# Modulation column sums by PE transpose and a Vector reduction, and a new order of the x1 normalisation and first MLP weight splits around the end of the mixer

A Trainium2 kernel in raw Bass, reviewed for correctness before it was run.

## The reference

~~~python
import jax, jax.numpy as jnp
from jax import lax
import numpy as np
D_MODEL = 2048
BATCH = 1
SEQ = 512
DEPTH = 1
D_MIX = D_MODEL
D_LRU = D_MIX // 2
N_LRU_BLOCKS = 16
LRU_BLOCK = D_LRU // N_LRU_BLOCKS
CONV_WIDTH = 4
LRU_C = 8.0
D_ATT = D_MIX - D_LRU
ATT_HEAD_DIM = 128
N_ATT_HEADS = D_ATT // ATT_HEAD_DIM
Q_BLOCK = 128
D_FF = 4 * D_MODEL
N_MOD = 6
EPS = 1e-6
D_IN_PROJ = 2 * D_LRU + 3 * D_ATT + N_ATT_HEADS
kernel_name = "hymba_rglru_fox_sandwich_adaln"
def rms_norm(x, g):
    xf = x.astype(jnp.float32)
    y = xf * lax.rsqrt(jnp.mean(jnp.square(xf), axis=-1, keepdims=True) + EPS)
    return (y * g.astype(jnp.float32)).astype(x.dtype)
def modulate(h, shift, scale):
    return h * (1 + scale[:, None, :]) + shift[:, None, :]
def causal_depthwise_conv(u, w, b):
    C = u.shape[-1]
    out = lax.conv_general_dilated(
        u, w[:, None, :], window_strides=(1,), padding=[(CONV_WIDTH - 1, 0)],
        dimension_numbers=("NWC", "WIO", "NWC"), feature_group_count=C)
    return out + b
def rg_lru(xc, w_rg, b_rg, w_ig, b_ig, lam):
    B, S, C = xc.shape
    xb = xc.reshape(B, S, N_LRU_BLOCKS, LRU_BLOCK)
    r = jax.nn.sigmoid(jnp.einsum("bsni,nij->bsnj", xb, w_rg).reshape(B, S, C) + b_rg)
    i = jax.nn.sigmoid(jnp.einsum("bsni,nij->bsnj", xb, w_ig).reshape(B, S, C) + b_ig)
    log_a = -LRU_C * r.astype(jnp.float32) * jax.nn.softplus(-lam.astype(jnp.float32))
    a = jnp.exp(log_a)
    mult = jnp.sqrt(-jnp.expm1(2.0 * log_a))
    bx = mult * (i * xc).astype(jnp.float32)
    def combine(left, right):
        a1, b1 = left
        a2, b2 = right
        return a1 * a2, a2 * b1 + b2
    _, h = lax.associative_scan(combine, (a, bx), axis=1)
    return h.astype(xc.dtype)
def fox_attention(q, k, v, log_f):
    B, S, H, Dh = q.shape
    n_blocks = S // Q_BLOCK
    F = jnp.cumsum(log_f, axis=1).transpose(0, 2, 1)
    qb = q.reshape(B, n_blocks, Q_BLOCK, H, Dh).transpose(1, 0, 2, 3, 4)
    Fq = F.reshape(B, H, n_blocks, Q_BLOCK).transpose(2, 0, 1, 3)
    key_pos = jnp.arange(S)
    scale = Dh ** -0.5
    def attend_block(args):
        qi, Fi, blk = args
        s = jnp.einsum("bqhd,bkhd->bhqk", qi, k, preferred_element_type=jnp.float32) * scale
        bias = Fi[..., :, None] - F[..., None, :]
        q_pos = blk * Q_BLOCK + jnp.arange(Q_BLOCK)
        causal = key_pos[None, :] <= q_pos[:, None]
        logits = jnp.where(causal, s + bias, -jnp.inf)
        p = jax.nn.softmax(logits, axis=-1)
        return jnp.einsum("bhqk,bkhd->bqhd", p.astype(v.dtype), v)
    out = lax.map(attend_block, (qb, Fq, jnp.arange(n_blocks)))
    return out.transpose(1, 0, 2, 3, 4).reshape(B, S, H, Dh)
def setup_inputs(seed: int = 0) -> dict:
    key = jax.random.key(seed)
    ks = jax.random.split(key, 24)
    L, D = DEPTH, D_MODEL
    nrm = jax.random.normal
    def gain(k, n):
        return 1.0 + 0.05 * nrm(k, (L, n), jnp.float32)
    a0 = jax.random.uniform(ks[12], (L, D_LRU), jnp.float32, minval=0.9, maxval=0.999)
    return {
        "x": nrm(ks[0], (BATCH, SEQ, D), jnp.float32),
        "c": nrm(ks[1], (BATCH, D), jnp.float32),
        "w_ada": 0.5 * nrm(ks[2], (L, D, N_MOD * D), jnp.float32) * D ** -0.5,
        "b_ada": 0.01 * nrm(ks[3], (L, N_MOD * D), jnp.float32),
        "g_pre_mix": gain(ks[4], D),
        "g_post_mix": gain(ks[5], D),
        "g_pre_mlp": gain(ks[6], D),
        "g_post_mlp": gain(ks[7], D),
        "w_in": nrm(ks[8], (L, D, D_IN_PROJ), jnp.float32) * D ** -0.5,
        "conv_w": nrm(ks[9], (L, CONV_WIDTH, D_LRU), jnp.float32) * CONV_WIDTH ** -0.5,
        "conv_b": 0.01 * nrm(ks[10], (L, D_LRU), jnp.float32),
        "w_rg": nrm(ks[11], (L, N_LRU_BLOCKS, LRU_BLOCK, LRU_BLOCK), jnp.float32) * LRU_BLOCK ** -0.5,
        "b_rg": 0.01 * nrm(ks[13], (L, D_LRU), jnp.float32),
        "w_ig": nrm(ks[14], (L, N_LRU_BLOCKS, LRU_BLOCK, LRU_BLOCK), jnp.float32) * LRU_BLOCK ** -0.5,
        "b_ig": 0.01 * nrm(ks[15], (L, D_LRU), jnp.float32),
        "lru_lambda": jnp.log(a0) - jnp.log1p(-a0),
        "b_forget": jax.random.uniform(ks[16], (L, N_ATT_HEADS), jnp.float32, minval=1.0, maxval=4.0),
        "g_lru_out": gain(ks[17], D_LRU),
        "g_att_out": gain(ks[18], D_ATT),
        "w_out": nrm(ks[19], (L, D_MIX, D), jnp.float32) * D_MIX ** -0.5,
        "w_ff1": nrm(ks[20], (L, D, D_FF), jnp.float32) * D ** -0.5,
        "w_ff2": nrm(ks[21], (L, D_FF, D), jnp.float32) * D_FF ** -0.5,
    }
def reference(x, c, w_ada, b_ada, g_pre_mix, g_post_mix, g_pre_mlp, g_post_mlp, w_in, conv_w, conv_b,
              w_rg, b_rg, w_ig, b_ig, lru_lambda, b_forget, g_lru_out, g_att_out, w_out, w_ff1, w_ff2):
    B, S, _ = x.shape
    c_act = jax.nn.silu(c)
    split_at = [D_LRU, 2 * D_LRU, 2 * D_LRU + D_ATT, 2 * D_LRU + 2 * D_ATT, 2 * D_LRU + 3 * D_ATT]
    for l in range(DEPTH):
        mod = c_act @ w_ada[l] + b_ada[l]
        sh1, sc1, gt1, sh2, sc2, gt2 = jnp.split(mod, N_MOD, axis=-1)
        h = modulate(rms_norm(x, g_pre_mix[l]), sh1, sc1)
        proj = h @ w_in[l]
        u_lru, u_gate, q, k, v, f_logit = jnp.split(proj, split_at, axis=-1)
        xc = causal_depthwise_conv(u_lru, conv_w[l], conv_b[l])
        y_lru = rg_lru(xc, w_rg[l], b_rg[l], w_ig[l], b_ig[l], lru_lambda[l]) * jax.nn.gelu(u_gate)
        q = q.reshape(B, S, N_ATT_HEADS, ATT_HEAD_DIM)
        k = k.reshape(B, S, N_ATT_HEADS, ATT_HEAD_DIM)
        v = v.reshape(B, S, N_ATT_HEADS, ATT_HEAD_DIM)
        log_f = jax.nn.log_sigmoid((f_logit + b_forget[l]).astype(jnp.float32))
        y_att = fox_attention(q, k, v, log_f).reshape(B, S, D_ATT)
        y = jnp.concatenate([rms_norm(y_lru, g_lru_out[l]), rms_norm(y_att, g_att_out[l])], axis=-1) @ w_out[l]
        x = x + gt1[:, None, :] * rms_norm(y, g_post_mix[l])
        h = modulate(rms_norm(x, g_pre_mlp[l]), sh2, sc2)
        y = jnp.square(jax.nn.relu(h @ w_ff1[l])) @ w_ff2[l]
        x = x + gt2[:, None, :] * rms_norm(y, g_post_mlp[l])
    return x
_drawn_inputs = setup_inputs
def setup_inputs(seed=0):
    import zlib
    import numpy as np
    out = dict(_drawn_inputs(seed))
    spreads = {}
    factors = {'b_ada': 3.546,
     'g_pre_mix': 3.179,
     'g_post_mix': 3.594,
     'g_pre_mlp': 3.634,
     'g_post_mlp': 3.89,
     'conv_b': 8.0,
     'b_rg': 57.955,
     'b_ig': 48.554,
     'g_lru_out': 5.506,
     'g_att_out': 5.555}
    for name, (base, spread) in spreads.items():
        noise = np.random.default_rng([zlib.crc32(name.encode()), seed]).standard_normal(out[name].shape)
        drawn = base * np.exp(spread * noise) if base else spread * noise
        out[name] = __import__('jax').numpy.asarray(drawn.astype(out[name].dtype))
    for name, factor in factors.items():
        out[name] = (out[name] * factor).astype(out[name].dtype)
    return out
~~~

## The kernel before

This version passed the check below.

Parts that the change does not touch are left out, as marked.

~~~python
from contextlib import ExitStack
import concourse.bass as bass
from concourse import mybir
F32 = mybir.dt.float32
F32R = mybir.dt.float32r
ALU = mybir.AluOpType
ACT = mybir.ActivationFunctionType
AX = mybir.AxisListType.X
P = 128
EPS = 1e-6
LRU_C = 8.0
MASKED = -1e30
RING = 4
COLS = 512
LAG = 3
def hybrid_layer(nc, x, c, w_ada, b_ada, g_pre_mix, g_post_mix, g_pre_mlp, g_post_mlp, w_in, conv_w, conv_b,
                 w_rg, b_rg, w_ig, b_ig, lru_lambda, b_forget, g_lru_out, g_att_out, w_out, w_ff1, w_ff2, out):
    S, D = x.shape[1], x.shape[2]
    D_LRU, D_ATT, D_FF = conv_b.shape[1], g_att_out.shape[1], w_ff1.shape[2]
    HEADS = b_forget.shape[1]
    DH = D_ATT // HEADS
    CW = conv_w.shape[1]
    LB = w_rg.shape[2]
    KT = D // P
    NT = S // P
    CT = D_LRU // P
    CHUNKS = 8
    FT = D_FF // CHUNKS // P
# ... lines 29 to 32 left out
    U_LAST = 2 * KT // 2
    U_PROJ = U_LAST + 2
    U_ATT = U_PROJ + 8 * 8
    U_OUT = U_ATT + HEADS
    U_MLP = U_OUT + 24
    PER_CHUNK = 32
    U_LOOP = U_MLP + PER_CHUNK
    REST = [(2, 0), (0, 1), (1, 1), (2, 1), (3, 0), (3, 1)]
# ... lines 41 to 54 left out
    POS_LOOP = len(stream)
    assert len(ada_pos) == 16 * 8 and PER_CHUNK % RING == 0
    COLUMNS_AT = {1: 6, 2: 4, 3: 4, 4: 4, 5: 4, 6: 4, 7: 2}
    ADA_COL = [base * D + g * COLS for base in (4, 3, 2, 5) for g in range(4)]
# ... lines 59 to 69 left out
    with ExitStack() as ctx:
        def sb(name, shape, dt=F32):
            return ctx.enter_context(nc.sbuf_tensor(name, shape, dt))
        def sem(name):
            return ctx.enter_context(nc.semaphore(name))
        def overlay(*specs):
            with ExitStack() as phase:
                return [phase.enter_context(nc.sbuf_tensor(n, s, d)) for n, s, d in specs]
        raw = sb("raw", [P, RING, 2 * COLS])
        w_hi = sb("w_hi", [P, RING, 2 * COLS], F32R)
        w_lo = sb("w_lo", [P, RING, 2 * COLS], F32R)
        ident = sb("ident", [P, P])
        ones = sb("ones", [P, P])
        causal = sb("causal", [P, P])
        vrow = sb("vrow", [P, P])
        vcol = sb("vcol", [P, 112])
        acc = sb("acc", [P, 2, COLS])
        acc_init = sb("acc_init", [P, COLS])
        g_row = sb("g_row", [P, COLS])
        ssq = sb("ssq", [P, COLS])
        cc = sb("cc", [P, 4, KT])
        A1, S1, A2, S2 = (sb(n, [P, KT]) for n in ("A1", "S1", "A2", "S2"))
        stat = sb("stat", [P, 96])
        lam = sb("lam", [P, 8, CT])
        wf_raw = sb("wf_raw", [P, KT, HEADS])
        bf = sb("bf", [HEADS, 1])
        eps = sb("eps", [P, 1])
        G_PRE_MIX, G_PRE_MLP, CONVW, CONVB, B_RG, B_IG, LAMBDA, G_LRU, G_ATT = 0, 16, 32, 64, 72, 80, 88, 96, 104
        h_hi, x_tok, gst0, xnT, gst1, junk = overlay(
            ("h_hi", [P, KT, COLS], F32R), ("x_tok", [P, NT, D], F32), ("gst0", [P, 8, 2, 256], F32),
            ("xnT", [P, KT, COLS], F32), ("gst1", [P, 8, 2, 256], F32), ("junk", [P, D], F32))
        _, h_lo, hs, rg, ig, ut, wrg, wig, a_sq, sq = overlay(
            ("pad2", [P, KT, COLS], F32), ("h_lo", [P, KT, COLS], F32R), ("hs", [P, CT, COLS], F32),
            ("rg", [P, CT, COLS], F32), ("ig", [P, CT, COLS], F32), ("ut", [P, CT, COLS], F32),
            ("wrg", [P, CT, P], F32), ("wig", [P, CT, P], F32), ("a_sq", [P, 2, COLS], F32), ("sq", [P, COLS], F32))
        yl_hi, yl_lo, ya_hi, ya_lo, yacc, qT, kT, vv, LP, PT, nF, nFm = overlay(
            ("yl_hi", [P, CT, COLS], F32R), ("yl_lo", [P, CT, COLS], F32R), ("ya_hi", [P, HEADS, COLS], F32R),
            ("ya_lo", [P, HEADS, COLS], F32R), ("yacc", [P, NT, 2, COLS], F32), ("qT", [P, HEADS, S], F32),
            ("kT", [P, HEADS, S], F32), ("vv", [P, NT, D_ATT], F32), ("LP", [P, 1280], F32), ("PT", [P, 1280], F32),
            ("nF", [P, 2, S], F32), ("nFm", [P, S], F32))
        _, x1T = overlay(("pad7", [P, KT, COLS], F32), ("x1T", [P, KT, COLS], F32))
        *_, wf_hi, wf_lo = overlay(("pad3", [P, 128 * 256], F32), ("wf_hi", [P, KT, P], F32R), ("wf_lo", [P, KT, P], F32R))
        _, xr, yg, G1, xr2, x1diag, junk2 = overlay(
            ("pad4", [P, 64 * 256], F32), ("xr", [P, 2, D], F32), ("yg", [P, NT, D], F32), ("G1", [P, D], F32),
            ("xr2", [P, D], F32), ("x1diag", [P, NT, P], F32), ("junk2", [P, D], F32))
        x1r, _, u_hi, _, u_lo, G2, rt, u_full_t, junk3 = overlay(
            ("x1r", [P, NT, D], F32), ("pad5", [P, 32 * 256], F32), ("u_hi", [P, FT, COLS], F32R),
            ("pad6", [P, 32 * 256], F32), ("u_lo", [P, FT, COLS], F32R), ("G2", [P, D], F32),
            ("rt", [P, 2, COLS], F32), ("u_full_t", [P, COLS], F32), ("junk3", [P, COLS], F32))
        gst = [(gst0, gst1)[q // 2][:, q % 2 * 4:q % 2 * 4 + 4] for q in range(4)]
        y2 = yg
        banks = [ctx.enter_context(nc.psum_tensor(f"bank{b}", [P, COLS], F32)) for b in range(8)]
        SET_P, SET_Q = banks[:4], banks[4:]
        f_scr = nc.dram_tensor("f_scratch", [HEADS, S], F32, kind="Internal").ap()
        x1_scr = nc.dram_tensor("x1_scratch", [S, D], F32, kind="Internal").ap()
# ... lines 125 to 171 left out
        XS, XR, RL, RA, YS, YR, X1S, X1R_, FS, FR, NM, ES = 0, 4, 8, 12, 16, 32, 40, 44, 48, 64, 72, 80
        def col(base, i=0, n=1):
            return vcol[:, base + i:base + i + n]
        block = ctx.enter_context(nc.Block())
        SCORE_AT = {3: (banks[4], 0), 2: (banks[5], 0), 0: (banks[5], 3 * P), 1: (banks[6], 0)}
        LP_AT = [0, P, 3 * P, 6 * P]
        PT_PSUM = {0: (banks[4], 0), 1: (banks[5], 0), 3: (banks[5], 3 * P), 2: (banks[6], 0)}
        PT_AT = {0: 0, 1: 4 * P, 3: 7 * P, 2: 8 * P}
        GATE2_AFTER = (12, 18, 21, 26)
        @block.sync
        def _(sp):
# ... lines 183 to 254 left out
            def chunk(ck):
                for j in range(PER_CHUNK):
                    slot, _ = chunk_raw(1, j)
                    sp.wait_ge(lo_ready, ck * PER_CHUNK + (U_MLP + j - RING - 7))
                    sp.dma_start(raw[:, slot].rearrange("p (k n) -> p k n", k=2), mlp_source(ck, j)).then_inc(raw_in[slot], 16)
            with sp.Fori(1, CHUNKS - 1) as ck:
# ... lines 261 to 269 left out
        def _(pe):
# ... lines 271 to 280 left out
                    b, cols = bank_of[m], slice(m * P, (m + 1) * P)
                    pe.matmul(b[:, :], lo[:, cols], act_hi[:, kt, :], start=(kt == 0), stop=False)
                    pe.matmul(b[:, :], hi[:, cols], act_lo[:, kt, :], start=False, stop=False)
                    last = pe.matmul(b[:, :], hi[:, cols], act_hi[:, kt, :], start=False, stop=(kt == n_kt - 1))
                return last
            def token_major(bank_of, w, act_hi, act_lo, kt, n_kt, tiles=range(NT)):
                hi, lo = w
                for t in tiles:
                    b, tok = bank_of[t], slice(t * P, (t + 1) * P)
                    pe.matmul(b[:, :], act_lo[:, kt, tok], hi, start=(kt == 0), stop=False)
                    pe.matmul(b[:, :], act_hi[:, kt, tok], lo, start=False, stop=False)
                    last = pe.matmul(b[:, :], act_hi[:, kt, tok], hi, start=False, stop=(kt == n_kt - 1))
                return last
            def sums_ready(m):
                if m < 8:
                    pe.wait_ge(gst_used, 4 * (m + 1))
                else:
                    pe.wait_ge(ada_used, 8 * (m - 7))
            def column_job(m, bank):
                sums_ready(m)
                for b in range(4):
                    last = pe.matmul(bank[:, b:b + 1], acc[:, m % 2, b * P:(b + 1) * P], ones[:, 0:1], start=True, stop=True)
                last.then_inc(acc_read, 1)
            def row_job(m, bank):
                sums_ready(m)
                pe.matmul(bank[:, :], ones[:, :], acc[:, m % 2, :], start=True, stop=True).then_inc(acc_read, 1)
            def stats_job(bank):
                for t in range(NT):
                    last = pe.matmul(bank[:, t:t + 1], ssq[:, t * P:(t + 1) * P], ones[:, 0:1], start=True, stop=True)
                last.then_inc(row_done, 1)
            pe.wait_ge(const_ready, 1)
            for t in range(NT):
                pe.wait_ge(x_scaled, t + 1)
                if t >= 2:
                    pe.wait_ge(xt_copied, 4 * (t - 1))
                for kt in range(KT):
                    last = pe.transpose(banks[4 * (t % 2) + kt // 4][:, kt % 4 * P:(kt % 4 + 1) * P],
                                        x_tok[:, t, kt * P:(kt + 1) * P], ident[:, :])
                    if kt % 4 == 3:
                        last.then_inc(xt_done, 1)
            pe.wait_ge(const_ready, 2)
            pe.wait_ge(vec_in, 16 * 9)
            pe.wait_ge(xt_copied, KT)
            pe.transpose(banks[7][:, 0:112], vrow[0:112, :], ident[0:112, 0:112]).then_inc(vec_turned, 1)
            pe.wait_ge(vcol_ready, 1)
            column_job(0, banks[7])
            for j in range(8):
                for n, group, blocks in ((2 * j, SET_P, range(4)), (2 * j + 1, SET_Q, range(3))):
# ... lines 329 to 333 left out
                    if n == 2 * j and j + 1 < 8:
                        pe.wait_ge(mod_read, j + 1)
                        column_job(j + 1, banks[7])
            pe.wait_ge(mod_read, 8)
            for n in (U_LAST, U_LAST + 1):
                unit_ready(n)
# ... lines 340 to 342 left out
            def gates(ch):
# ... lines 344 to 349 left out
                pe.matmul(banks[b][:, :], wrg[:, ch, :], hs[:, ch, :], start=True, stop=True)
                pe.matmul(banks[b + 1][:, :], wig[:, ch, :], hs[:, ch, :], start=True, stop=True).then_inc(z_done, 1)
            def scores(h):
                if h == 0:
                    pe.wait_ge(q_copied, HEADS)
                    pe.wait_ge(k_copied, HEADS)
                    pe.wait_ge(v_copied, 4)
                    pe.wait_ge(mod_read, 8 + 7)
                else:
                    pe.wait_ge(pt_copied, 3 * h)
# ... lines 360 to 365 left out
            GATES_AFTER = {U_PROJ: [0], U_PROJ + 1: [1], U_PROJ + 2: [2], U_PROJ + 3: [3], U_PROJ + 5: [4, 5], U_PROJ + 7: [6, 7]}
            pe.wait_ge(gw_in, 64)
            for gi in range(8):
                bank_of = (SET_P, SET_Q)[gi % 2]
                other = (SET_Q, SET_P)[gi % 2][0]
                if gi >= 2:
                    pe.wait_ge(mod_read, 8 + gi - 1)
                if gi == 0:
                    pe.wait_ge(u_copied, 4)
# ... lines 375 to 426 left out
            def weigh_values(h):
                pe.wait_ge(pt_copied, 3 * (h + 1))
                if h == 0:
                    pe.wait_ge(v_copied, 8)
                    pe.wait_ge(mod_read, 8 + 8)
                else:
                    pe.wait_ge(ya_lo_ready, h)
# ... lines 434 to 499 left out
            for t in range(NT):
                pe.wait_ge(x1diag_ready, t + 1)
                if t == 0:
                    pe.wait_ge(half_copied, 16)
# ... lines 504 to 572 left out
        def _(act):
# ... lines 574 to 587 left out
            def row_rms(t):
                act.wait_ge(x_in[t], 16)
                if t:
                    act.wait_ge(x_ssq, t)
                act.activation(junk[:, :], x_tok[:, t], ACT.Square, accum_out=stat[:, XS + t:XS + t + 1]).then_inc(x_ssq, 1)
                act.wait_ge(x_ssq, t + 1)
                act.activation(stat[:, XR + t:XR + t + 1], stat[:, XS + t:XS + t + 1], ACT.Sqrt, bias=eps[:, :],
# ... lines 595 to 619 left out
            for j in range(8):
                hi_part(2 * j)
                hi_part(2 * j + 1)
                act.wait_ge(mod_read, j + 1)
                for kt in (2 * j, 2 * j + 1):
                    act.activation(h_hi[:, kt, :], xnT[:, kt, :], ACT.Identity, bias=S1[:, kt:kt + 1],
                                   scale=A1[:, kt:kt + 1]).then_inc(h_hi_ready, 1)
            def copy_u(ch):
                act.activation(ut[:, ch, :], banks[ch][:, :], ACT.Copy).then_inc(u_copied, 1)
            def sigmoids(ch):
                act.wait_ge(z_done, ch + 1)
                b = 4 + 2 * (ch % 2)
                act.activation(rg[:, ch, :], banks[b][:, :], ACT.Sigmoid, bias=col(B_RG, ch)).then_inc(sig_done, 1)
                act.activation(ig[:, ch, :], banks[b + 1][:, :], ACT.Sigmoid, bias=col(B_IG, ch)).then_inc(sig_done, 1)
            def decay(ch):
                act.wait_ge(kp_ready, 1)
# ... lines 636 to 648 left out
            def exps(h):
                for e, i in enumerate((1, 0, 2, 3)):
                    act.wait_ge(neg_max, 4 * h + e + 1)
                    n_keys = (i + 1) * P
                    act.activation(LP[:, LP_AT[i]:LP_AT[i] + n_keys], LP[:, LP_AT[i]:LP_AT[i] + n_keys], ACT.Exp,
                                   bias=stat[:, NM + i:NM + i + 1], accum_out=stat[:, ES + i:ES + i + 1]).then_inc(exp_done, 1)
            for n in range(U_LAST, U_ATT + LAG):
                hi_part(n)
                if n == U_ATT:
                    exps(0)
                if n == U_ATT + 1:
                    act.wait_ge(unit_used, U_ATT - 4)
                    for ch in range(CT):
                        act.activation(yl_hi[:, ch, :], hs[:, ch, :], ACT.Copy, scale=col(G_LRU, ch)).then_inc(yl_hi_ready, 1)
                done = n - LAG + 1
                if done == U_LAST:
# ... lines 665 to 706 left out
                if e == 7 * 8 + 1:
                    act.wait_ge(row_done, 1)
                    act.activation(stat[:, RL:RL + NT], banks[2][:, 0:NT], ACT.Sqrt, bias=eps[:, :], scale=1.0 / D_LRU).then_inc(row_std, 1)
                for gi in (6, 7):
                    if done == U_PROJ + 8 * (gi + 1):
# ... lines 712 to 723 left out
            def head_out(h):
# ... lines 725 to 727 left out
                act.activation(g_row[:, :], banks[7][:, :], ACT.Square).then_inc(ya_sq, 1)
                act.activation(ya_hi[:, h, :], banks[7][:, :], ACT.Copy, scale=col(G_ATT, h)).then_inc(ya_hi_ready, 1)
            def copy_half(bank_of, dst):
                for t in range(NT):
                    act.activation(dst(t), bank_of[t][:, :], ACT.Copy, scale=stat[:, RL + t:RL + t + 1]).then_inc(half_copied, 1)
            act.wait_ge(row_ready, 1)
            for h in range(HEADS):
# ... lines 735 to 745 left out
            def square_y(r, t):
# ... lines 747 to 750 left out
                act.activation(junk2[:, 0:COLS], yg[:, t, g * COLS:(g + 1) * COLS], ACT.Square,
                               accum_out=stat[:, YS + 4 * t + g:YS + 4 * t + g + 1]).then_inc(y_sq, 1)
            def mix_evacuation(r):
                g, half = REST[r]
# ... lines 755 to 761 left out
            for n in range(U_OUT + LAG, U_MLP):
                hi_part(n)
                done = n - LAG + 1 - U_OUT
                if done == 3:
                    act.wait_ge(row_done, 2)
                    act.activation(stat[:, RA:RA + NT], banks[4][:, 0:NT], ACT.Sqrt, bias=eps[:, :], scale=1.0 / D_ATT).then_inc(row_std, 1)
                if done and done % 4 == 0:
                    mix_evacuation(done // 4 - 1)
# ... lines 770 to 773 left out
                               scale=1.0 / D).then_inc(mix_std, 1)
            def x1_rms(t):
                act.wait_ge(x1_done, t + 1)
                act.wait_ge(y_sq, 12 + t + 1)
                if t:
                    act.wait_ge(x1_ssq, t)
                act.activation(junk2[:, :], yg[:, t, :], ACT.Square, accum_out=stat[:, X1S + t:X1S + t + 1]).then_inc(x1_ssq, 1)
                act.wait_ge(x1_ssq, t + 1)
                act.activation(stat[:, X1S + t:X1S + t + 1], stat[:, X1S + t:X1S + t + 1], ACT.Sqrt, bias=eps[:, :],
                               scale=1.0 / D).then_inc(x1_std, 1)
            def copy_turned_x1(t):
                for g in range(4):
                    act.wait_ge(x1t_done, 4 * t + g + 1)
                    act.activation(x1T[:, 4 * g:4 * g + 4, t * P:(t + 1) * P],
                                   (SET_P, SET_Q)[t % 2][g][:, :].rearrange("p (k n) -> p k n", n=P), ACT.Copy).then_inc(x1t_copied, 1)
            def modulate(kt):
                act.wait_ge(x1t_copied, 4 * (NT - 1) + kt // 4 + 1)
                act.activation(h_hi[:, kt, :], x1T[:, kt, :], ACT.Identity, bias=S2[:, kt:kt + 1],
                               scale=A2[:, kt:kt + 1]).then_inc(h2_hi_ready, 1)
            for t in range(NT):
                mix_rms(t)
                x1_rms(t)
            for t in range(NT):
                if t:
                    hi_part(U_MLP + t - 1)
                copy_turned_x1(t)
            def hidden(ck, g):
                for m in range(4):
                    e = 4 * g + m
                    act.wait_ge(unit_used, ck * PER_CHUNK + (U_MLP + 8 * (g + 1)))
                    if e >= 2 or not (isinstance(ck, int) and ck == 0):
                        act.wait_ge(u_sq, ck * 8 + (e - 1))
                    act.activation(rt[:, m % 2, :], (SET_P, SET_Q)[g][m][:, :], ACT.Relu).then_inc(relu_done, 1)
                    act.wait_ge(relu_done, ck * 8 + (e + 1))
                    act.activation(u_hi[:, e, :], rt[:, m % 2, :], ACT.Square).then_inc(u_hi_ready, 1)
            def hi_of_chunk(ck, j):
                slot, count = chunk_raw(ck, j)
                act.wait_ge(raw_in[slot], count)
                act.wait_ge(unit_used, ck * PER_CHUNK + (U_MLP + j - RING + 1))
                act.activation(w_hi[:, (U_MLP + j) % RING], raw[:, slot], ACT.Copy).then_inc(hi_ready, 1)
            def chunk(ck, j0=0, last=False):
                for j in range(j0, PER_CHUNK):
                    hi_of_chunk(ck, j)
                    if j == 7 + LAG:
                        hidden(ck, 0)
                    if j == 15 + LAG:
                        hidden(ck, 1)
                    if last and j in (19 + LAG, 23 + LAG):
                        final_squares((j - 19 - LAG) // 4)
            def final_square(g, t):
# ... lines 824 to 826 left out
                act.activation(junk3[:, :], y2[:, t, g * COLS:(g + 1) * COLS], ACT.Square,
                               accum_out=stat[:, FS + 4 * t + g:FS + 4 * t + g + 1]).then_inc(f_ssq, 1)
            def final_squares(g):
                for t in range(NT):
# ... lines 831 to 846 left out
        def _(dve):
            steps = [0]
            def step(ins):
                ins.then_inc(dve_step, 1)
                steps[0] += 1
                dve.wait_ge(dve_step, steps[0])
            def lo_part(n):
                slot, _, s = unit(n)
                dve.wait_ge(hi_ready, n + 1)
# ... lines 856 to 875 left out
                        if m >= 2:
                            dve.wait_ge(acc_read, m - 1)
                    ins = dve.scalar_tensor_tensor(a, row, cc[:, 2, k:k + 1], a if k else acc_init[:, :], ALU.mult, ALU.add)
                    if k == 0:
                        ins.then_inc(acc_first, 1)
                        dve.wait_ge(acc_first, m + 1)
                    elif r == len(rows) - 1:
                        ins.then_inc(used, 1)
                        dve.wait_ge(used, count)
                    else:
                        step(ins)
            def start_sums(j, q):
                dve.wait_ge(gst_in[q], 32 * (j + 1))
                weigh_rows(j, 4 * q, [gst[q][:, r].rearrange("p a b -> p (a b)") for r in range(4)], gst_used, 4 * j + q + 1)
            def ada_unit(a):
                cg, r = divmod(a, 8)
                slot, count = place(ada_pos[a])
                dve.wait_ge(raw_in[slot], count)
                weigh_rows(8 + cg, 2 * r, [raw[:, slot, 0:COLS], raw[:, slot, COLS:]], ada_used, a + 1)
            def take_start(j):
                dve.wait_ge(acc_read, j + 1)
                step(dve.scalar_tensor_tensor(A1[:, 2 * j:2 * j + 2], banks[7][:, 0:2], 1.0, col(G_PRE_MIX, 2 * j, 2), ALU.add, ALU.mult))
                dve.tensor_copy(S1[:, 2 * j:2 * j + 2], banks[7][:, 2:4]).then_inc(mod_read, 1)
            def take_columns(cg, bank):
                dve.wait_ge(acc_read, 8 + cg + 1)
                if cg < 4:
                    dve.scalar_tensor_tensor(A2[:, 4 * cg:4 * cg + 4], bank[:, 0:4], 1.0, col(G_PRE_MLP, 4 * cg, 4),
                                             ALU.add, ALU.mult).then_inc(mod_read, 1)
                else:
                    dve.tensor_copy(S2[:, 4 * cg - 16:4 * cg - 12], bank[:, 0:4]).then_inc(mod_read, 1)
            def take_gate(q, bank):
                dve.wait_ge(acc_read, 17 + q)
                dve.wait_ge(gain_in, 16 * (q + 1))
                dst = (G1, G2)[q // 4][:, q % 4 * COLS:(q % 4 + 1) * COLS]
                dve.tensor_tensor(dst, bank[:, :], g_row[:, :], ALU.mult).then_inc(gate_ready, 1)
            for t in range(NT):
                dve.wait_ge(x_std, t + 1)
                step(dve.reciprocal(stat[:, XR + t:XR + t + 1], stat[:, XR + t:XR + t + 1]))
                dve.tensor_scalar(x_tok[:, t, :], x_tok[:, t, :], stat[:, XR + t:XR + t + 1], None, ALU.mult).then_inc(x_scaled, 1)
            dve.wait_ge(const_ready, 4)
            for j in range(8):
                start_sums(j, 0)
                if j:
                    take_start(j - 1)
                for q in range(1, 4):
                    start_sums(j, q)
                lo_part(2 * j)
            take_start(7)
            dve.wait_ge(lam_exp, 1)
            log1p_part(lam[:, 1, :], lam[:, 2, :], lam[:, 3, :], lam[:, 4, :], lam[:, 5, :])
            step(dve.tensor_scalar(lam[:, 2, :], col(LAMBDA, 0, CT), -1.0, 0.0, ALU.mult, ALU.max))
            step(dve.scalar_tensor_tensor(lam[:, 3, :], lam[:, 5, :], 2.0, lam[:, 2, :], ALU.mult, ALU.add))
            step(dve.tensor_scalar(lam[:, 6, :], lam[:, 3, :], LRU_C, None, ALU.mult))
            dve.tensor_scalar(lam[:, 7, :], lam[:, 3, :], -LRU_C, None, ALU.mult).then_inc(kp_ready, 1)
            def conv(ch):
                dve.wait_ge(u_copied, ch + 1)
# ... lines 932 to 940 left out
            def one_minus_square(ch):
                dve.wait_ge(decay_ready, ch + 1)
                dve.scalar_tensor_tensor(ut[:, ch, :], a_sq[:, ch % 2, :], 1.0, ut[:, ch, :], ALU.add, ALU.mult).then_inc(m_ready, 1)
            def recurrence(ch):
                dve.wait_ge(root_ready, ch + 1)
                dve.wait_ge(ix_ready, ch + 1)
                dve.tensor_tensor(ig[:, ch, :], ut[:, ch, :], ig[:, ch, :], ALU.mult).then_inc(bx_ready, 1)
                dve.wait_ge(bx_ready, ch + 1)
                dve.tensor_tensor_scan(hs[:, ch, :], rg[:, ch, :], ig[:, ch, :], 0.0, ALU.mult, ALU.add).then_inc(scan_done, 1)
            def gate(ch):
                dve.wait_ge(gelu_done, ch + 1)
                dve.wait_ge(scan_done, ch + 1)
                dve.tensor_tensor(hs[:, ch, :], hs[:, ch, :], ut[:, ch, :], ALU.mult).then_inc(y_done, 1)
            def forget():
# ... lines 955 to 959 left out
                step(dve.memset(t(5), 1.0))
                dve.tensor_tensor_scan(t(7), t(5), t(4), 0.0, ALU.mult, ALU.add).then_inc(nf_ready, 1)
            def lru_low(ch):
                dve.wait_ge(yl_hi_ready, ch + 1)
# ... lines 964 to 966 left out
            def softmax_rows(h):
                dve.wait_ge(nf_in[h % 2], 16 * (h // 2 + 1))
                dve.wait_ge(nfm_ready, h + 1)
                for e, i in enumerate((1, 0, 2, 3)):
# ... lines 971 to 975 left out
                    L = LP[:, LP_AT[i]:LP_AT[i] + (i + 1) * P]
# ... lines 977 to 979 left out
                    step(dve.scalar_tensor_tensor(L[:, i * P:], nFm[:, i * P:(i + 1) * P], nF0, b[:, c0 + i * P:c0 + (i + 1) * P],
                                                  ALU.subtract, ALU.add))
                    dve.tensor_reduce(stat[:, NM + i:NM + i + 1], L, AX, ALU.max, negate=True).then_inc(neg_max, 1)
                dve.wait_ge(exp_done, 4 * (h + 1))
                step(dve.reciprocal(stat[:, ES:ES + NT], stat[:, ES:ES + NT]))
                for i in range(NT):
                    L = LP[:, LP_AT[i]:LP_AT[i] + (i + 1) * P]
                    dve.tensor_scalar(L, L, stat[:, ES + i:ES + i + 1], None, ALU.mult).then_inc(prob_ready, 1)
            for n in range(U_LAST, U_ATT + LAG):
                lo_part(n)
# ... lines 990 to 1017 left out
                if e == 7 * 8 + 2:
                    dve.wait_ge(row_std, 1)
                    dve.reciprocal(stat[:, RL:RL + NT], stat[:, RL:RL + NT]).then_inc(row_ready, 1)
                if e == 7 * 8 + 6 + LAG:
                    take_columns(7, banks[7])
# ... lines 1023 to 1034 left out
            def sum_y(r, t):
                g = REST[r][0]
                cols = slice(g * COLS, (g + 1) * COLS)
                dve.scalar_tensor_tensor(yg[:, t, cols], (SET_P, SET_Q)[r % 2][t][:, :], stat[:, RA + t:RA + t + 1],
                                         yacc[:, t, g, :] if g < 2 else yg[:, t, cols], ALU.mult, ALU.add).then_inc(y_sum, 1)
            def gate_y(r, t):
                g = REST[r][0]
# ... lines 1042 to 1047 left out
                    ada_unit(a)
                done = n - LAG + 1 - U_OUT
                if done == 3:
                    take_gate(0, banks[5])
                    dve.wait_ge(row_std, 2)
                    step(dve.reciprocal(stat[:, RA:RA + NT], stat[:, RA:RA + NT]))
                for q, at in ((1, 7), (2, 15), (3, 19)):
                    if done == at:
                        take_gate(q, SET_P[0] if q < 3 else SET_Q[0])
                r = done // 4 - 1
                if r >= 1 and REST[r][1]:
                    if done % 4 == 0:
                        dve.wait_ge(unit_used, U_OUT + 4 * r + 4)
                        dve.wait_ge(half_copied, {0: 4, 1: 8, 2: 12}[REST[r][0]])
                        for t in range(NT):
                            sum_y(r, t)
                    elif done % 4 == 1:
                        for t in range(NT):
                            gate_y(r, t)
            last = len(REST) - 1
            dve.wait_ge(half_copied, 16)
            for t in range(NT):
                dve.wait_ge(mix_tile, t + 1) if t < NT - 1 else dve.wait_ge(unit_used, U_MLP)
                sum_y(last, t)
                gate_y(last, t)
                dve.tensor_reduce(stat[:, YR + t:YR + t + 1], stat[:, YS + 4 * t:YS + 4 * t + 4], AX, ALU.add).then_inc(mix_sum, 1)
                dve.wait_ge(mix_std, t + 1)
                step(dve.reciprocal(stat[:, YR + t:YR + t + 1], stat[:, YR + t:YR + t + 1]))
                dve.wait_ge(xr_in[t], 16)
                dve.wait_ge(y_gated, 12 + t + 1)
                src = xr2[:, :] if t == 2 else xr[:, t % 2, :]
                dve.scalar_tensor_tensor(yg[:, t, :], yg[:, t, :], stat[:, YR + t:YR + t + 1], src, ALU.mult, ALU.add).then_inc(x1_done, 1)
                if t == NT - 1:
                    lo_part(U_MLP)
                dve.wait_ge(x1_std, t + 1)
                step(dve.reciprocal(stat[:, X1R_ + t:X1R_ + t + 1], stat[:, X1S + t:X1S + t + 1]))
                dve.tensor_scalar(x1diag[:, t, :], ident[:, :], stat[:, X1R_ + t:X1R_ + t + 1], None, ALU.mult).then_inc(x1diag_ready, 1)
            lo_part(U_MLP + 1)
            lo_part(U_MLP + 2)
            def modulate(kt):
                dve.wait_ge(h2_hi_ready, kt + 1)
                h = x1T[:, kt, :]
                dve.tensor_scalar(h, h, A2[:, kt:kt + 1], S2[:, kt:kt + 1], ALU.mult, ALU.add).then_inc(h2_sum, 1)
                dve.wait_ge(h2_sum, kt + 1)
                dve.tensor_tensor(h_lo[:, kt, :], h, h_hi[:, kt, :].bitcast(F32), ALU.subtract).then_inc(h2_lo_ready, 1)
            def lo_of_chunk(ck, j):
                slot, _ = chunk_raw(ck, j)
                s = (U_MLP + j) % RING
                dve.wait_ge(hi_ready, ck * PER_CHUNK + (U_MLP + j + 1))
                dve.tensor_tensor(w_lo[:, s], raw[:, slot], w_hi[:, s].bitcast(F32), ALU.subtract).then_inc(lo_ready, 1)
            def hidden(ck, g):
                for m in range(4):
                    e = 4 * g + m
                    dve.wait_ge(relu_done, ck * 8 + (e + 1))
                    if e or not (isinstance(ck, int) and ck == 0):
                        dve.wait_ge(u_lo_ready, ck * 8 + e)
                    dve.tensor_tensor(u_full_t[:, :], rt[:, m % 2, :], rt[:, m % 2, :], ALU.mult).then_inc(u_sq, 1)
                    dve.wait_ge(u_sq, ck * 8 + (e + 1))
                    dve.wait_ge(u_hi_ready, ck * 8 + (e + 1))
                    dve.tensor_tensor(u_lo[:, e, :], u_full_t[:, :], u_hi[:, e, :].bitcast(F32), ALU.subtract).then_inc(u_lo_ready, 1)
            def add_out(ck, g, j_end, first=False):
                bank_of = (SET_P, SET_Q)[g % 2]
                cols = slice(g * COLS, (g + 1) * COLS)
                dve.wait_ge(unit_used, ck * PER_CHUNK + (U_MLP + j_end))
                if first:
                    dve.wait_ge(x1_stored, 16 * NT)
                else:
                    dve.wait_ge(y2_done, ck * 16 + 4 * g)
                for t in range(NT):
                    if first:
                        dve.tensor_copy(y2[:, t, cols], bank_of[t][:, :]).then_inc(y2_done, 1)
                    else:
                        dve.tensor_tensor(y2[:, t, cols], bank_of[t][:, :], y2[:, t, cols], ALU.add).then_inc(y2_done, 1)
            def gate_out(g, t):
                dve.wait_ge(f_ssq, 4 * g + t + 1)
# ... lines 1123 to 1161 left out
            for t in range(NT):
                dve.wait_ge(out_tile, t + 1)
                dve.tensor_tensor(y2[:, t, cols], SET_Q[t][:, :], y2[:, t, cols], ALU.add).then_inc(y2_done, 1)
                gate_out(g, t)
                dve.tensor_reduce(stat[:, FR + t:FR + t + 1], stat[:, FS + 4 * t:FS + 4 * t + 4], AX, ALU.add).then_inc(fin_sum, 1)
                dve.wait_ge(fin_std, t + 1)
                step(dve.reciprocal(stat[:, FR + t:FR + t + 1], stat[:, FR + t:FR + t + 1]))
                dve.wait_ge(y2_gated, 4 * g + t + 1)
                dve.wait_ge(x1r_in, 16 * NT)
                for half in range(2):
                    h = slice(half * (D // 2), (half + 1) * (D // 2))
                    dve.scalar_tensor_tensor(x1r[:, t, h], y2[:, t, h], stat[:, FR + t:FR + t + 1], x1r[:, t, h],
                                             ALU.mult, ALU.add).then_inc(out_ready, 1)
        @block.gpsimd
        def _(pool):
            pool.memset(ident[:, :], 0.0).then_inc(pool_step, 1)
            pool.memset(causal[:, :], 0.0).then_inc(pool_step, 1)
            pool.wait_ge(pool_step, 2)
            pool.affine_select(out=ident[:, :], in_=ident[:, :], compare_op=ALU.not_equal, fill=1.0, base=0,
                               pattern=[[-1, P]], channel_multiplier=1).then_inc(const_ready, 1)
            pool.memset(ones[:, :], 1.0).then_inc(const_ready, 1)
            pool.memset(eps[:, :], EPS).then_inc(const_ready, 1)
            pool.memset(acc_init[:, :], 0.0).then_inc(const_ready, 1)
# ... lines 1185 to 1195 left out
            for j in range(8):
# ... lines 1197 to 1199 left out
                for kt in (2 * j, 2 * j + 1):
                    pool.wait_ge(h_hi_ready, kt + 1)
                    pool.tensor_scalar(xnT[:, kt, :], xnT[:, kt, :], A1[:, kt:kt + 1], S1[:, kt:kt + 1], ALU.mult,
                                       ALU.add).then_inc(h_sum, 1)
                    pool.wait_ge(h_sum, kt + 1)
                    pool.tensor_tensor(h_lo[:, kt, :], xnT[:, kt, :], h_hi[:, kt, :].bitcast(F32), ALU.subtract).then_inc(h_lo_ready, 1)
# ... lines 1206 to 1208 left out
            for ch in range(CT):
# ... lines 1210 to 1212 left out
                else:
                    pool.wait_ge(ssq_done, ch)
                    pool.tensor_tensor(sq[:, :], hs[:, ch, :], hs[:, ch, :], ALU.mult).then_inc(pool_step, 1)
                    pool.wait_ge(pool_step, 3 + ch)
                    pool.tensor_tensor(ssq[:, :], ssq[:, :], sq[:, :], ALU.add).then_inc(ssq_done, 1)
            pool.wait_ge(ssq_done, CT)
            pool.memset(wf_hi[:, :, :].bitcast(F32), 0.0).then_inc(wf_zero, 1)
# ... lines 1220 to 1225 left out
            def mask_nf(h):
# ... lines 1227 to 1229 left out
                pool.tensor_tensor(nFm[:, :].rearrange("p (i k) -> p i k", k=P), nF[:, h % 2, :].rearrange("p (i k) -> p i k", k=P),
                                   causal[:, :].unsqueeze(1).to_broadcast([P, NT, P]), ALU.add).then_inc(nfm_ready, 1)
            pool.wait_ge(nf_ready, 1)
            pool.dma_start(f_scr[:, :], ut[0:HEADS, 7, :]).then_inc(nf_stored, 16)
# ... lines 1234 to 1238 left out
            for h in range(HEADS):
# ... lines 1240 to 1247 left out
                else:
                    pool.wait_ge(att_ssq, h)
                    pool.tensor_tensor(ssq[:, :], ssq[:, :], g_row[:, :], ALU.add).then_inc(att_ssq, 1)
            def load_gain(q):
                pool.wait_ge(gate_ready, q) if q else pool.wait_ge(att_ssq, HEADS)
# ... lines 1253 to 1273 left out
            pool.wait_ge(x1_stored, 16 * NT)
            pool.wait_ge(unit_used, U_MLP + (CHUNKS - 1) * PER_CHUNK + 16)
            for t in range(NT):
                pool.dma_start(x1r[:, t, :], x1_scr[t * P:(t + 1) * P, :]).then_inc(x1r_in, 16)
    return nc
_INS = ['x', 'c', 'w_ada', 'b_ada', 'g_pre_mix', 'g_post_mix', 'g_pre_mlp', 'g_post_mlp', 'w_in', 'conv_w', 'conv_b',
        'w_rg', 'b_rg', 'w_ig', 'b_ig', 'lru_lambda', 'b_forget', 'g_lru_out', 'g_att_out', 'w_out', 'w_ff1', 'w_ff2']
def kernel(**inputs):
# ... lines 1282 to 1287 left out
    for name in _INS:
        a = _np.ascontiguousarray(inputs[name])
        arrays[f"in_{name}_dram"] = a
        args.append(nc.dram_tensor(f"in_{name}_dram", a.shape, _mybir.dt.from_np(a.dtype), kind="ExternalInput").ap())
    shape = tuple(inputs["x"].shape)
    args.append(nc.dram_tensor("out_0_dram", shape, _mybir.dt.float32, kind="ExternalOutput").ap())
# ... lines 1294 to 1297 left out
~~~

## The change

The AdaLN column sums used fp32 matmuls against a single column of ones. They now use four PE transposes that fill one PSUM bank, and the Vector engine sums each 128-wide block, into a small `mod` tile before forming A1/S1/A2 and straight into S2.

At the end of the mixer, the diagonal for token tile t-1 is built after `sum_y` of tile t, so the Vector engine has work while ScalarE finishes the x1 statistics. The high parts of the first MLP weight units move ahead of the last x1 statistics, so their low parts can start sooner.

~~~diff
--- before.py
+++ after.py
@@ -93,8 +93,9 @@
         lam = sb("lam", [P, 8, CT])
         wf_raw = sb("wf_raw", [P, KT, HEADS])
         bf = sb("bf", [HEADS, 1])
         eps = sb("eps", [P, 1])
+        mod = sb("mod", [P, 4])
         G_PRE_MIX, G_PRE_MLP, CONVW, CONVB, B_RG, B_IG, LAMBDA, G_LRU, G_ATT = 0, 16, 32, 64, 72, 80, 88, 96, 104
         h_hi, x_tok, gst0, xnT, gst1, junk = overlay(
             ("h_hi", [P, KT, COLS], F32R), ("x_tok", [P, NT, D], F32), ("gst0", [P, 8, 2, 256], F32),
             ("xnT", [P, KT, COLS], F32), ("gst1", [P, 8, 2, 256], F32), ("junk", [P, D], F32))
@@ -298,9 +299,9 @@
                     pe.wait_ge(ada_used, 8 * (m - 7))
             def column_job(m, bank):
                 sums_ready(m)
                 for b in range(4):
-                    last = pe.matmul(bank[:, b:b + 1], acc[:, m % 2, b * P:(b + 1) * P], ones[:, 0:1], start=True, stop=True)
+                    last = pe.transpose(bank[:, b * P:(b + 1) * P], acc[:, m % 2, b * P:(b + 1) * P], ident[:, :])
                 last.then_inc(acc_read, 1)
             def row_job(m, bank):
                 sums_ready(m)
                 pe.matmul(bank[:, :], ones[:, :], acc[:, m % 2, :], start=True, stop=True).then_inc(acc_read, 1)
@@ -791,13 +792,16 @@
                 act.activation(h_hi[:, kt, :], x1T[:, kt, :], ACT.Identity, bias=S2[:, kt:kt + 1],
                                scale=A2[:, kt:kt + 1]).then_inc(h2_hi_ready, 1)
             for t in range(NT):
                 mix_rms(t)
+                if t == NT - 1:
+                    hi_part(U_MLP)
+                    hi_part(U_MLP + 1)
                 x1_rms(t)
             for t in range(NT):
-                if t:
-                    hi_part(U_MLP + t - 1)
                 copy_turned_x1(t)
+                if t == 1:
+                    hi_part(U_MLP + 2)
             def hidden(ck, g):
                 for m in range(4):
                     e = 4 * g + m
                     act.wait_ge(unit_used, ck * PER_CHUNK + (U_MLP + 8 * (g + 1)))
@@ -893,17 +897,22 @@
                 dve.wait_ge(raw_in[slot], count)
                 weigh_rows(8 + cg, 2 * r, [raw[:, slot, 0:COLS], raw[:, slot, COLS:]], ada_used, a + 1)
             def take_start(j):
                 dve.wait_ge(acc_read, j + 1)
-                step(dve.scalar_tensor_tensor(A1[:, 2 * j:2 * j + 2], banks[7][:, 0:2], 1.0, col(G_PRE_MIX, 2 * j, 2), ALU.add, ALU.mult))
-                dve.tensor_copy(S1[:, 2 * j:2 * j + 2], banks[7][:, 2:4]).then_inc(mod_read, 1)
+                step(dve.tensor_reduce(mod[:, :], banks[7][:, :].rearrange("p (b n) -> p b n", n=P), AX, ALU.add))
+                step(dve.scalar_tensor_tensor(A1[:, 2 * j:2 * j + 2], mod[:, 0:2], 1.0, col(G_PRE_MIX, 2 * j, 2), ALU.add, ALU.mult))
+                dve.tensor_copy(S1[:, 2 * j:2 * j + 2], mod[:, 2:4]).then_inc(mod_read, 1)
+                dve.wait_ge(mod_read, j + 1)
             def take_columns(cg, bank):
                 dve.wait_ge(acc_read, 8 + cg + 1)
+                by_block = bank[:, :].rearrange("p (b n) -> p b n", n=P)
                 if cg < 4:
-                    dve.scalar_tensor_tensor(A2[:, 4 * cg:4 * cg + 4], bank[:, 0:4], 1.0, col(G_PRE_MLP, 4 * cg, 4),
+                    step(dve.tensor_reduce(mod[:, :], by_block, AX, ALU.add))
+                    dve.scalar_tensor_tensor(A2[:, 4 * cg:4 * cg + 4], mod[:, :], 1.0, col(G_PRE_MLP, 4 * cg, 4),
                                              ALU.add, ALU.mult).then_inc(mod_read, 1)
                 else:
-                    dve.tensor_copy(S2[:, 4 * cg - 16:4 * cg - 12], bank[:, 0:4]).then_inc(mod_read, 1)
+                    dve.tensor_reduce(S2[:, 4 * cg - 16:4 * cg - 12], by_block, AX, ALU.add).then_inc(mod_read, 1)
+                dve.wait_ge(mod_read, 8 + cg + 1)
             def take_gate(q, bank):
                 dve.wait_ge(acc_read, 17 + q)
                 dve.wait_ge(gain_in, 16 * (q + 1))
                 dst = (G1, G2)[q // 4][:, q % 4 * COLS:(q % 4 + 1) * COLS]
@@ -1065,24 +1074,27 @@
                         for t in range(NT):
                             gate_y(r, t)
             last = len(REST) - 1
             dve.wait_ge(half_copied, 16)
+            def x1_diagonal(t):
+                dve.wait_ge(x1_std, t + 1)
+                step(dve.reciprocal(stat[:, X1R_ + t:X1R_ + t + 1], stat[:, X1S + t:X1S + t + 1]))
+                dve.tensor_scalar(x1diag[:, t, :], ident[:, :], stat[:, X1R_ + t:X1R_ + t + 1], None, ALU.mult).then_inc(x1diag_ready, 1)
             for t in range(NT):
                 dve.wait_ge(mix_tile, t + 1) if t < NT - 1 else dve.wait_ge(unit_used, U_MLP)
                 sum_y(last, t)
+                if t:
+                    x1_diagonal(t - 1)
                 gate_y(last, t)
                 dve.tensor_reduce(stat[:, YR + t:YR + t + 1], stat[:, YS + 4 * t:YS + 4 * t + 4], AX, ALU.add).then_inc(mix_sum, 1)
                 dve.wait_ge(mix_std, t + 1)
                 step(dve.reciprocal(stat[:, YR + t:YR + t + 1], stat[:, YR + t:YR + t + 1]))
                 dve.wait_ge(xr_in[t], 16)
                 dve.wait_ge(y_gated, 12 + t + 1)
                 src = xr2[:, :] if t == 2 else xr[:, t % 2, :]
                 dve.scalar_tensor_tensor(yg[:, t, :], yg[:, t, :], stat[:, YR + t:YR + t + 1], src, ALU.mult, ALU.add).then_inc(x1_done, 1)
-                if t == NT - 1:
-                    lo_part(U_MLP)
-                dve.wait_ge(x1_std, t + 1)
-                step(dve.reciprocal(stat[:, X1R_ + t:X1R_ + t + 1], stat[:, X1S + t:X1S + t + 1]))
-                dve.tensor_scalar(x1diag[:, t, :], ident[:, :], stat[:, X1R_ + t:X1R_ + t + 1], None, ALU.mult).then_inc(x1diag_ready, 1)
+            lo_part(U_MLP)
+            x1_diagonal(NT - 1)
             lo_part(U_MLP + 1)
             lo_part(U_MLP + 2)
             def modulate(kt):
                 dve.wait_ge(h2_hi_ready, kt + 1)
~~~

## The check

The check is the build for the chip, then a run in the instruction-level simulator with its race detector on. The run must end, and the outputs must be finite and agree with the reference within bounds. The ways it can end:

A. it passes
B. a data race: two accesses to the same memory (SBUF, PSUM or DRAM) that nothing orders, a PSUM bank conflict among them
C. a semaphore race: a wait that different increments can meet, or an increment or clear that is not ordered with a wait and can change what the wait sees
D. deadlock or hang: instructions wait on each other for ever, whether the build finds the cycle, the simulator stops, or the run times out
E. NaN or inf turns up in an output or on the way
F. wrong values: finite, but they differ from the reference by more than the check allows
G. a read of memory that was never written or still holds another tile's data, or an access out of bounds
H. the build refuses the kernel: no space, an operand or instruction that the hardware rules do not allow, or a check of the builder such as low-precision accumulation
I. the chip stops the program with an error

## The review, before the run

**Column sums, PSUM footprint.** This is the riskiest part, because `column_job` used to write `bank[:, b:b + 1]`, columns 0 to 3, and now writes all 512.
- Start phase: banks[7]. The second group of each trip uses only `range(3)` of SET_Q, so bank 7 is free. The x transposes are evacuated by `pe.wait_ge(xt_copied, KT)` and the vector transpose by `vcol_ready`. The next job waits `mod_read, j + 1`, and units 16 and 17 wait `mod_read, 8`.
- Projection phase: `other`, a bank of the other set. A later group waits `mod_read, 8 + gi - 1`. At gi=2 that is 9, so cg 0 has been taken.
- Attention: `scores(0)` waits 15 and `weigh_values(0)` waits 16, which covers cg 7 in banks[7].
- The old matmuls had `start=True`, which already cleared written bits over the whole bank. No accumulation group could therefore be open in columns 4 to 511. The visible evacuations read whole banks, so orderings that sufficed for four columns suffice for 512. Parts of these call sites are left out.

**Transpose operands.** fp32 in, fp32 identity and fp32 PSUM out, 128×128, four per bank: the same form as the x_tok transposes. `ident` is covered by `const_ready, 1`. The last transpose carries `acc_read`, and PE completes in order.

**Layout and numerics.** The transpose puts column index on partitions and the 128 partial sums on the free axis. Reducing "p (b n) -> p b n" over X gives [P, 4], the old values. It is all fp32, with one PSUM input.

**`mod` reuse.** The reduce is stepped. In `take_start` the A1 operation is stepped and the S1 copy is closed by `dve.wait_ge(mod_read, j + 1)`. In `take_columns` the wait is 8+cg+1. Only the Vector engine increments `mod_read`, giving 1..8 and then 9..16, so each target has one producer. Extra `step` calls keep `steps[0]` consistent, and none of the changed calls is in the Fori body.

**SBUF space.** Fixed tiles take about 63.6 KB and the largest overlays 144 KiB, about 211,000 bytes against about 208 KiB, per the Trainium skill's "SBUF — State Buffer". Sixteen more bytes fit, even padded, and all overlays shift together.

**Reordered tail, cycle hunt.**
- For t ≥ 1 the Vector engine does `sum_y(t)`, then `x1_diagonal(t-1)`, which waits `x1_std, t`. ScalarE runs `x1_rms(t-1)` before `mix_rms(t)`, and it needs only `x1_done, t`. There is no cycle.
- At t=3 ScalarE does `mix_rms(3)`, hi U_MLP, hi U_MLP+1, `x1_rms(3)`. The Vector engine reaches `x1_done` 4 from `mix_std` 4, then lo U_MLP, then `x1_diagonal(3)`. If the load of U_MLP+1 needs lo U_MLP to free its slot, that is still reached without `x1_std` 4.
- The high parts need `unit_used` of U_MLP-3 and U_MLP-2. `sum_y(last, 3)` already waited for U_MLP.
- The third high part comes after `copy_turned_x1(1)`. PE tile 1 needs only diagonal 1, issued in trip 2, plus whatever frees SET_Q.
- High and low parts keep the order U_MLP, +1, +2, so `hi_ready` and `lo_ready` keep their meanings.

**PE x1 transposes.** Diagonals arrive later than before, never earlier relative to `sum_y`. Tile 1 overwrites SET_Q, which the last `sum_y` calls read. The old code already needed a wait there, since diagonal 1 used to precede `sum_y` 2 and 3. That wait is in the left-out lines.

**Overlays.** x1diag shares bytes with LP and later G2. It is written no earlier, and `x1_std` 4 is still consumed before the MLP gates. junk2 stays ordered by `y_sq` and `x1_ssq`.

**Least trust.** The left-out SP stream order around U_MLP. A load of U_MLP+1 queued behind something that needs `x1_std` 4 would deadlock. An x1 store needs only `x1_done`, which is available, so this looks closed.

A 90%, B 3%, C 1%, D 3%, E 0.5%, F 1%, G 0.5%, H 1%, I 0%.

Forecast: A.

## The result

The version passed the check.

## Which parts matter

Each of these was run through the same check:

- the change without its part at lines 302 to 302 (from `last = pe.matmul(bank[:, b:b + 1], acc[:, m % 2, b * P:(b + 1) * P], o`) of the kernel before: gave wrong values ("output 0 (1, 512, 2048): relative error 1.092e+00 (under 2e-2 is asked for); farthest at (0, 194, 1596): -11.615501403808594 for 10.049514770507812")
- the change without its part at lines 897 to 905 (from `step(dve.scalar_tensor_tensor(A1[:, 2 * j:2 * j + 2], banks[7][:, 0:2]`) of the kernel before: gave wrong values ("output 0 (1, 512, 2048): relative error 5.844e-01 (under 2e-2 is asked for); farthest at (0, 314, 1203): 3.7110822200775146 for -7.6157636642456055")

## Why

**The two halves of the column sum agree.** `column_job` transposes four 128-wide blocks of `acc` into one bank. Column j of block b then holds partition j's share of that block. The Vector engine sums each block with `banks[7][:, :].rearrange("p (b n) -> p b n", n=P)`, which gives the four values per partition that the matmuls against `ones[:, 0:1]` gave directly.

The two ablations settle that each half needs the other.
- With the old matmuls and the new reduction, the run gave a relative error of 1.092e+00. Only columns 0 to 3 are written, so the reduction adds 508 leftover columns per partition. In the start phase those leftovers are finite: the x transposes of tiles 1 and 3 fill bank 7 completely with kt 12 to 15. That fits a report of wrong values rather than NaN.
- With the transposes and the old readers, the error was 5.844e-01. `banks[7][:, 0:2]` and `[:, 2:4]` then hold the shares of only four partitions of block 0.

**The larger PSUM footprint has an owner at each place.** In the start phase, `pe.wait_ge(xt_copied, KT)` and `pe.wait_ge(vcol_ready, 1)` precede `column_job(0, banks[7])`, and SET_Q is used with `range(3)`. Each later job follows `pe.wait_ge(mod_read, j + 1)`. In the projection, `pe.wait_ge(mod_read, 8 + gi - 1)` guards the reuse of a set. `scores(0)` waits for 15 and `weigh_values(0)` for 16, so bank 7 is read before attention output lands there. Some call sites and evacuations are left out; the pass covers them only as a whole.

**`mod` is read only after it is written.** Each reduction into it is wrapped in `step`. In the printed code `mod_read` is raised only by the Vector engine, to 8 by the start jobs and then to 16. The added waits `j + 1` and `8 + cg + 1` therefore each have one meaning, and they keep the next reduction behind the last reader of `mod`. A version that uses `mod` without these waits, or with an unstepped reduction, was not run.

**The moved diagonal makes no cycle.** In trip t ≥ 1 the Vector engine calls `x1_diagonal(t - 1)`, which waits for `x1_std` to reach t. ScalarE raises that in `x1_rms(t - 1)`, which stands before `mix_rms(t)` in its order and needs `x1_done` at t. The Vector engine raised that at the end of trip t-1.

The slip nearby would be `x1_diagonal(t)` placed in trip t ahead of the instruction that raises `x1_done`. The Vector engine would wait there for `x1_std` t+1. ScalarE's `x1_rms(t)` would wait for `x1_done` t+1, which stands later in the Vector order. That deadlock was not run.

**The weight splits keep their order.** `hi_part` runs for U_MLP, U_MLP+1 and U_MLP+2 exactly once each, and `lo_part` in the same order, so the counts on `hi_ready` and `lo_ready` keep their meaning. A call left behind in the old loop would have shifted every later count (not run).

**Not settled.** No run isolates the reordered tail, the new waits or the moved splits. The PE wait that keeps tile 1's transposes off SET_Q until the last `sum_y` is not printed and must be among the left-out lines. No time is shown.

## On a chip

The pass says nothing of speed. The Trainium skill's "TensorE: Matmul & The Clock Gate" says that transpose mode does not count as busy for the PE clock gate in the same way as matmuls, so any gain from the transposes has to be measured. Same-engine ordering of `mod` does not rest on the simulator alone: the code puts a semaphore wait between each write and each read.

## The review in hindsight

The forecast was right. The deciding step was to follow the footprint of `column_job` from four columns to a full bank through the start, projection and attention phases, each with a numeric `mod_read` target. The layout line, "The transpose puts column index on partitions and the 128 partial sums on the free axis", is borne out by the pass, and the ablation that kept the old readers agrees with it.

The cycle hunt in the tail also followed the code order of both engines, and the pass agrees with it as a whole.

One sentence is too broad: "The visible evacuations read whole banks, so orderings that sufficed for four columns suffice for 512." `softmax_rows` reads only parts of banks, and `SCORE_AT` puts a score block in bank 5 from column `3 * P`. Such a reader would not have overlapped four columns at the start of its bank. The conclusion still holds there, because `scores` waits for `mod_read` 15 first. That count was in the review, but the general sentence did not need to carry the argument.

## What to carry to other kernels

When a producer's layout in PSUM changes, check every consumer in the same pass: here either half alone gave finite wrong values and no other report. When a write grows from a few columns to a whole bank, list each other user of that bank and the count that orders it, including readers of columns that the smaller write never touched. On the Vector engine, put a semaphore wait between writing a small statistic and using it in the next instruction, as the Trainium skill's "VectorE: DVE Perf Modes" reports stale reads without one.
